# A change to a kernel

A Trainium2 kernel in Tile. Each change is traced through the code before it is run; then its result is given, and at the end why.

## The inputs

From the reference program:

~~~python
D_MODEL = 1024
BATCH = 1
SEQ = 256
DEPTH = 2
CTX_LEN = 256
GRID_W = 64
Q_BLOCK = 128
ROPE_THETA = 10000.0
NORM_EPS = 1e-6
HY_WIDTH = D_MODEL // 4
HY_SHORT = 3
HY_EMB = 33
HY_FILTER_HIDDEN = 64
HY_FAST_DECAY = 0.3
HY_SLOW_DECAY = 1.5
HY_DECAY_TARGET = 1e-2
DIFF_HEADS = 4
DIFF_WIDTH = D_MODEL // 4
DIFF_V_DIM = DIFF_WIDTH // DIFF_HEADS
DIFF_QK_DIM = DIFF_V_DIM // 2
GQA_HEAD_DIM = 64
GQA_WIDTH = D_MODEL // 2
GQA_HEADS = GQA_WIDTH // GQA_HEAD_DIM
GQA_KV_HEADS = GQA_HEADS // 4
GQA_REP = GQA_HEADS // GQA_KV_HEADS
MIX_WIDTH = HY_WIDTH + DIFF_WIDTH + GQA_WIDTH
OFF_DQ = 3 * HY_WIDTH
OFF_DK = OFF_DQ + 2 * DIFF_HEADS * DIFF_QK_DIM
OFF_DV = OFF_DK + 2 * DIFF_HEADS * DIFF_QK_DIM
OFF_GQ = OFF_DV + DIFF_WIDTH
OFF_GK = OFF_GQ + GQA_WIDTH
OFF_GV = OFF_GK + GQA_KV_HEADS * GQA_HEAD_DIM
IN_COLS = OFF_GV + GQA_KV_HEADS * GQA_HEAD_DIM
IN_SPLITS = [OFF_DQ, OFF_DK, OFF_DV, OFF_GQ, OFF_GK, OFF_GV]
D_FF = 256 * math.ceil(8 * D_MODEL / 3 / 256)
~~~

The reference program's inputs, by name, type and shape:

~~~text
x: float32 [1, 256, 1024]
c: float32 [1, 1024]
ctx: float32 [1, 256, 1024]
c_ctx: float32 [1024]
w_ada: float32 [2, 1024, 6144]
b_ada: float32 [2, 6144]
g_mix: float32 [2, 1024]
g_ffn: float32 [2, 1024]
w_in: float32 [2, 1024, 2304]
w_out: float32 [2, 1024, 1024]
hy_conv_w: float32 [2, 3, 768]
hy_conv_b: float32 [2, 768]
hy_w1: float32 [2, 33, 64]
hy_b1: float32 [2, 64]
hy_w2: float32 [2, 64, 64]
hy_b2: float32 [2, 64]
hy_w3: float32 [2, 64, 512]
hy_freq: float32 [2, 64]
hy_skip: float32 [2, 256]
diff_lq1: float32 [2, 32]
diff_lk1: float32 [2, 32]
diff_lq2: float32 [2, 32]
diff_lk2: float32 [2, 32]
diff_subln: float32 [2, 64]
gqa_qnorm: float32 [2, 64]
gqa_knorm: float32 [2, 64]
ffn_wg: float32 [1, 1024, 2816]
ffn_wu: float32 [1, 1024, 2816]
ffn_wd: float32 [1, 2816, 1024]
moe_router: float32 [1, 1024, 8]
moe_wg: float32 [1, 8, 1024, 3584]
moe_wu: float32 [1, 8, 1024, 3584]
moe_wd: float32 [1, 8, 3584, 1024]
g_final: float32 [1024]
~~~

## The kernel

This version passes the check below. Parts that the changes do not touch are left out, as marked.

~~~python
import math
from contextlib import ExitStack
import numpy as np
import concourse.bass as bass
import concourse.tile as tile
from concourse import mybir
from concourse._compat import with_exitstack
F32 = mybir.dt.float32
F32R = mybir.dt.float32r
I32 = mybir.dt.int32
AF = mybir.ActivationFunctionType
OP = mybir.AluOpType
AX = mybir.AxisListType
PSUM = bass.MemoryType.PSUM
D = 1024
KC = D // 128
SEQ = 256
DEPTH = 2
HY = 256
DFF = 2816
NE = 8
DFFE = 3584
EPS = 1e-6
DH, DQK, DV = 4, 32, 64
GH, GKV, GD = 8, 2, 64
OFF_DQ, OFF_DK, OFF_DV, OFF_GQ, OFF_GK = 768, 1024, 1280, 1536, 2048
R_CW, R_CB, R_SKIP, R_SUB, R_B1, R_B2, R_FREQ, R_GM, R_GF, R_BA = 0, 18, 24, 26, 27, 28, 29, 30, 38, 46
R_ALL = 94
MAGIC = 12582912.0
TWO_PI_HI = 6.28125
TWO_PI_MID = float(np.float32(2 * math.pi - 6.28125))
TWO_PI_LO = float(np.float32(2 * math.pi - 6.28125 - np.float64(np.float32(2 * math.pi - 6.28125))))
PI_SAFE = 3.1415925
CAPS = [192, 160, 96, 96, 64, 64, 64, 32]
COLS = [(0, 0, 0, "B"), (128, 1, 0, "B"), (256, 0, 128, "A"), (320, 4, 0, "A"), (384, 5, 0, "A"), (448, 6, 0, "A"),
        (512, 1, 128, "C"), (544, 2, 0, "C"), (576, 2, 32, "C"), (608, 2, 64, "C"), (640, 3, 0, "C"), (672, 3, 32, "C"),
        (704, 3, 64, "C"), (736, 7, 0, "C")]
WIDE = {"B": 128, "A": 64, "C": 32}
RAW = 16
UPS = [(0, 1024), (1024, 1024), (2048, 1024), (3072, 512)]
@with_exitstack
def trunk(ctx: ExitStack, tc: tile.TileContext, I, out, dbg=None):
    nc = tc.nc
    V, S, G, PE = nc.vector, nc.scalar, nc.gpsimd, nc.tensor
    def show(name, ap):
        if dbg is not None and name in dbg:
            nc.sync.dma_start(dbg[name], ap)
    def show4(name, aps):
        if dbg is not None and name in dbg:
            for t, ap in enumerate(aps):
                nc.sync.dma_start(dbg[name][:, t], ap)
    dr = ctx.enter_context(tc.tile_pool(name="spill", bufs=1, space=bass.MemoryType.DRAM))
    kq = ctx.enter_context(tc.tile_pool(name="keep", bufs=1))
    pa = ExitStack()
    kp = pa.enter_context(tc.tile_pool(name="consts", bufs=1))
    psum = pa.enter_context(tc.tile_pool(name="psum", bufs=2, space=PSUM))
    def bank(group, dt=F32):
        return psum.tile([128, 512], dt, name="ps" + group, tag=group, bufs=4 if group == "a" else 2)
    def run(g):
        for _ in g:
            pass
    def merge(*streams):
        done = [0] * len(streams)
        while True:
            left = [(done[j] / n, j) for j, (_, n) in enumerate(streams) if done[j] < n]
            if not left:
                break
            j = min(left)[1]
            next(streams[j][0], None)
            done[j] += 1
        for g, _ in streams:
            run(g)
    def chain(*gens):
        for g in gens:
            yield from g
    def fr(ap):
        return ap.bitcast(F32)
    rows = kp.tile([128, 2, 128], F32, name="rows")
    S.dma_start(rows, I["p_rows"].rearrange("l r c -> r l c"))
    kc1 = kp.tile([128, 386], F32, name="kc1")
    S.dma_start(kc1, I["k_one"])
    sel = kc1[:, 128:386]
    ident = kq.tile([128, 128], F32, name="ident")
    V.tensor_copy(ident, kc1[:, 0:128])
    identr = kq.tile([128, 128], F32R, name="identr")
    V.tensor_copy(identr, kc1[:, 0:128])
    nhalf = kq.tile([128, 16], F32, name="nhalf")
    V.memset(nhalf, -0.5)
    cst = kp.tile([128, KC, 32], F32, name="cst")
    V.memset(cst, 0.0)
    rT, gn, lam = [], [], []
    for i in range(DEPTH):
        rT.append(kp.tile([128, 128], F32, name=f"rT{i}"))
# ... lines 94 to 98 left out
    vecs = kp.tile([128, 2, 256], F32, name="vecs")
    rope = kp.tile([128, 2, 192], F32, name="rope")
    def head_params():
        nc.sync.dma_start(vecs, I["p_vecs"].rearrange("(o l) c -> o l c", o=1).to_broadcast([128, 2, 256]))
        nc.sync.dma_start(rope, I["k_rope"].rearrange("(t p) c -> p t c", p=128))
        for i in range(DEPTH):
            V.tensor_scalar(vecs[:, i, 0:64], vecs[:, i, 0:64], -GD ** -0.5, None, op0=OP.mult)
            gn.append(vecs[:, i, 0:128].rearrange("p (a d) -> p a d", a=2))
            lam.append(kp.tile([128, 1], F32, name=f"lam{i}"))
            ls = kp.tile([128, 2], F32, name="ls", bufs=2)
# ... lines 109 to 114 left out
    C4 = [kp.tile([128, 2, 2, 256], F32R, name=f"c4{j}") for j in range(2)]
    Hf = [None, None]
    def filters():
        with tc.tile_pool(name="flt", bufs=1) as fp:
            feat = fp.tile([33, 256], F32, name="feat")
            nc.sync.dma_start(feat, I["k_feat"])
            w1 = fp.tile([33, 2, 64], F32, name="w1")
            nc.sync.dma_start(w1, I["hy_w1"].rearrange("l k n -> k l n"))
            w2 = fp.tile([128, 128], F32, name="w2")
            V.memset(w2, 0.0)
            w3 = fp.tile([128, 512], F32, name="w3")
# ... lines 126 to 129 left out
            dec = fp.tile([128, 2, 512], F32, name="dec")
            nc.sync.dma_start(dec, I["k_dec"].rearrange("(t p) c -> p t c", p=128))
            dft = []
            for j in range(4):
                raw = wk.tile([128, 2, 256], F32, name="dftraw", tag="t2k", bufs=4)
                nc.sync.dma_start(raw, I["k_dft"][j].rearrange("(t p) k -> p t k", p=128))
                t = C4[j] if j < 2 else fp.tile([128, 2, 2, 256], F32R, name=f"dft{j}")
# ... lines 137 to 141 left out
            for w, r in ((w1.rearrange("k l n -> k (l n)"), R_B1), (w2, R_B2)):
                ps = bank("s")
                PE.matmul(ps[:, 0:256], w, a, start=True, stop=True)
                y = fp.tile([128, 256], F32, name="y", tag="hh")
                k = fp.tile([128, 256], F32, name="k", tag="hl")
# ... lines 147 to 150 left out
                for cc in (TWO_PI_HI, TWO_PI_MID, TWO_PI_LO):
                    V.scalar_tensor_tensor(y, k, -cc, y, op0=OP.mult, op1=OP.add)
                V.tensor_scalar(y, y, PI_SAFE, -PI_SAFE, op0=OP.min, op1=OP.max)
                a = fp.tile([128, 256], F32, name="a")
                S.activation(a, y, AF.Sin)
                yield
            for i in range(DEPTH):
                o = slice(64 * i, 64 * i + 64)
                hd = []
                for t in range(2):
                    ps = bank("s")
                    PE.matmul(ps, a[o, 128 * t:128 * t + 128], w3[o], start=True, stop=True)
                    hd.append(fp.tile([128, 512], F32, name="hd", tag="hd", bufs=2))
                    V.tensor_mul(hd[t], ps, dec[:, t])
                    yield
                Hf[i] = dr.tile([128, 2, 2, 256], F32, name=f"hf{i}")
                for j in range(2):
                    hs = fp.tile([128, 2, 256], F32, name="hs", tag="hs", bufs=2)
# ... lines 169 to 173 left out
                    hh = fp.tile([128, 2, 256], F32R, name="hh", tag="hh")
                    hl = fp.tile([128, 2, 256], F32R, name="hl", tag="hl")
# ... lines 176 to 178 left out
                    hf = fp.tile([128, 2, 256], F32, name="hf", tag="hs", bufs=2)
# ... lines 180 to 189 left out
    wp = pa.enter_context(tc.tile_pool(name="w", bufs=2))
    wk = pa.enter_context(tc.tile_pool(name="wk", bufs=2))
    up = pa.enter_context(tc.tile_pool(name="up", bufs=1))
    def wraw(src, a, b, pool=None, bufs=3):
        raw = (pool or wp).tile([128, a, b], F32, name="raw", tag="raw", bufs=bufs)
        nc.sync.dma_start(raw, src)
        return raw
    def wload(src, a, b, raw=None):
        raw = wraw(src, a, b) if raw is None else raw
        hi = wp.tile([128, a, b], F32R, name="whi", tag="whi")
        lo = wp.tile([128, a, b], F32R, name="wlo", tag="wlo")
        S.activation(hi, raw, AF.Copy)
        V.tensor_sub(lo, raw, fr(hi))
        return hi, lo
    def rows_k(w, c0, n, k0=0, k1=KC):
        return w[128 * k0:128 * k1, c0:c0 + n].rearrange("(k p) n -> p k n", p=128)
    def mm3(ps, l, r, first, last):
        PE.matmul(ps, l[0], r[0], start=first, stop=False)
        PE.matmul(ps, l[0], r[1], start=False, stop=False)
        PE.matmul(ps, l[1], r[0], start=False, stop=last)
    held, ada_tag = {}, ["t"]
    def ada_part(i, v, *pool, hbs=(0, 1)):
        if (i, v) not in held:
            held[i, v] = wk.tile([128, D], F32, name="adp", tag="adp", bufs=2)
# ... lines 214 to 225 left out
    def ada_cols(i, v, r=None, *pool, hbs=(0, 1)):
        yield from ada_part(i, v, *pool, hbs=hbs)
        adp = held.pop((i, v)) if 1 in hbs else held[i, v]
        ps = bank("t")
        k0, k1 = 4 * hbs[0], 4 * hbs[-1] + 4
        for k in range(k0, k1):
            PE.matmul(ps[:, 2 * k:2 * k + 2], adp[:, 128 * k:128 * k + 128], sel[:, 0:2], start=True, stop=True)
        if 0 in hbs:
            cols[i, v] = kp.tile([128, KC, 2], F32, name=f"col{i}{v}")
# ... lines 235 to 243 left out
    def ada_rows(i, v, dst):
        adp = held.pop((i, v))
        S.dma_start(adp[2:3], I["b_ada"][i:i + 1, D * v:D * v + D])
        for hb in range(2):
            sl = slice(512 * hb, 512 * hb + 512)
            for s, d in enumerate(dst):
                ps = bank("t")
                PE.matmul(ps, sel[:, 2 + 128 * s:130 + 128 * s], adp[:, sl], start=True, stop=True)
                S.activation(d[:, sl], ps, AF.Copy)
    def ada_sum(i, v, n, then, *args):
        acc = [wk.tile([128, D], F32, name="acc", tag="aTl" if s else "aTh") for s in range(n)]
        for k in range(KC):
            for hb in range(2):
                sl = slice(512 * hb, 512 * hb + 512)
                raw = wk.tile([128, 512], F32, name="raw", tag="t2k", bufs=4)
                c0 = D * v + 512 * hb
                nc.sync.dma_start(raw, I["w_ada"][i, 128 * k:128 * k + 128, c0:c0 + 512])
                for s, a in enumerate(acc):
                    c = cst[:, k, s:s + 1]
                    if k == 0:
# ... lines 264 to 269 left out
    def sum_cols(i, v, acc, ones, r=None):
        n = len(acc)
        ps = bank("t")
        for k in range(KC):
# ... lines 274 to 276 left out
        cols[i, v] = kp.tile([128, KC, n], F32, name=f"col{i}{v}")
# ... lines 278 to 283 left out
    def sum_rows(i, v, acc, ones, dst):
        for hb in range(2):
            sl = slice(512 * hb, 512 * hb + 512)
            row = wk.tile([1, 512], F32, name="brow", tag="t2k", bufs=4)
            S.dma_start(row, I["b_ada"][i:i + 1, D * v + 512 * hb:D * v + 512 * hb + 512])
            for a, d in zip(acc, dst):
                V.tensor_add(a[0:1, sl], a[0:1, sl], row)
                ps = bank("t")
                PE.matmul(ps, ones, a[:, sl], start=True, stop=True)
                S.activation(d[:, sl], ps, AF.Copy)
    def load_x(s):
        xs = [wk.tile([128, D], F32, name="xn", tag="aTl" if s else "aTh") for _ in range(2)]
        for t in range(2):
            nc.sync.dma_start(xs[t], I["ctx" if s else "x"][0, 128 * t:128 * t + 128])
        return xs
    def normed(H, s, xs=None):
        ss = wk.tile([128, 2, 2], F32, name="ss", tag="ss", bufs=2)
        rs = wk.tile([128, 2], F32, name="rs", tag="rs", bufs=2)
        if xs is None:
            srcs = H[2 * s:2 * s + 2]
            xs = [wk.tile([128, D], F32, name="xn", tag="aTl" if s else "aTh") for _ in range(2)]
        else:
            srcs = xs
        for hb in range(2):
            for t in range(2):
                sq = wk.tile([128, 512], F32, name="sq", tag="e", bufs=5)
# ... lines 310 to 316 left out
    def turn_x(xs, k2):
        ps = bank("ts"[k2 % 2])
        for kk in range(2):
            for t in range(2):
                k = 2 * k2 + kk
                PE.transpose(ps[:, 256 * kk + 128 * t:256 * kk + 128 * t + 128], xs[t][:, 128 * k:128 * k + 128], ident)
        return ps
    def modulate(s, ps, k2, col_a, col_b, uh, ul):
        tk = slice(256 * s, 256 * s + 256)
        u = wk.tile([128, 2, 256], F32, name="u", tag="t2k", bufs=4)
        for kk in range(2):
            k = 2 * k2 + kk
            S.activation(u[:, kk], ps[:, 256 * kk:256 * kk + 256], AF.Identity, bias=col_b[:, k, s:s + 1],
                         scale=col_a[:, k, s:s + 1])
        V.tensor_copy(uh[:, 2 * k2:2 * k2 + 2, tk], u)
        V.tensor_sub(ul[:, 2 * k2:2 * k2 + 2, tk], u, fr(uh[:, 2 * k2:2 * k2 + 2, tk]))
    def norm_T(col_a, col_b, uh, ul, xss):
        for s, xs in enumerate(xss):
            for k2 in range(KC // 2):
                modulate(s, turn_x(xs, k2), k2, col_a, col_b, uh, ul)
    def xblock(u, w, c0, n, tiles, take, pst=None, done=0):
        uh, ul = u
        kc = 1024 // n
        pst = pst or {}
        for k0 in range(done, KC, kc):
            hi, lo = wload(rows_k(w, c0, n, k0, k0 + kc), kc, n)
            for t, a, b in tiles:
# ... lines 344 to 354 left out
    def rope_apply(src, nm, half, c, s, tag):
        w = 2 * half
        t1 = wk.tile([128, nm, w], F32, name="t1", tag=tag, bufs=2)
        t2 = wk.tile([128, nm, w], F32, name="t2", tag=tag + "b", bufs=1)
        V.tensor_mul(t1, src, c[:, None, :].to_broadcast([128, nm, w]))
        for j in range(2):
            V.tensor_mul(t2[:, :, j * half:(j + 1) * half], src[:, :, (1 - j) * half:(2 - j) * half],
                         s[:, None, j * half:(j + 1) * half].to_broadcast([128, nm, half]))
        V.tensor_add(t1, t1, t2)
        return t1
    evac_n = [0]
    def evac(dst, src):
        evac_n[0] += 1
        if evac_n[0] % 2:
            S.activation(dst, src, AF.Copy)
        else:
            V.tensor_copy(dst, src)
    def softmax_block(ps, n, e, ssum):
        nm = wk.tile([128, 1], F32, name="nm", tag="nm", bufs=4)
        V.tensor_reduce(nm, ps[:, 0:n], axis=AX.X, op=OP.min)
        S.activation(e[:, 0:n], ps[:, 0:n], AF.Exp, bias=nm, scale=-1.0, accum_out=ssum)
    pair = {}
    def half_of(tag):
        if tag in pair:
            return pair.pop(tag)
        t = wk.tile([128, 2, 4, 128], F32, name="two", tag=tag, bufs=2)
        pair[tag] = t[:, 1]
        return t[:, 0]
    def to_keys(a, nk):
        ps = bank("t")
        for c in range(nk):
            PE.transpose(ps[:, 128 * c:128 * c + 128], a[:, 128 * c:128 * c + 128], ident)
        at = half_of("aTh")
        evac(at[:, 0:nk], ps[:, 0:128 * nk].rearrange("p (c q) -> p c q", q=128))
        return at
    blocks = [0]
    def etile():
        blocks[0] += 1
        if blocks[0] % 9 < 5:
            return wk.tile([128, 512], F32, name="e", tag="e", bufs=5)
        return half_of("aTl").rearrange("p c q -> p (c q)")
    def staged(units, lags, *stages):
        for n in range(len(units) + lags[-1]):
            for j, f in reversed(list(zip(lags, stages))):
                if 0 <= n - j < len(units):
                    f(*units[n - j])
            yield
    def keys_of(s):
        return (0, 4) if s == 0 else (2, 2)
    def mixer(i, u, streams, pools, begun, first, extra):
# ... lines 405 to 408 left out
        def take_dqk(t, ps):
# ... lines 410 to 414 left out
            st = wk.tile([128, 16, 3, 32], F32R, name="st", tag="st", bufs=1)
# ... lines 416 to 430 left out
        def take_dv(t, ps):
            evac(dv[:, t], ps[:, 0:256])
        dqk = xblock(u, w, OFF_DQ, 512, [(t, 0 if t < nq else 256, 512) for t in range(4)], take_dqk, begun, 4 if begun else 0)
        ap_ = pools("mix")
        qT = ap_.tile([96, 8, ntok], F32R, name="qT", tag="X1")
        kT = ap_.tile([96, 8, 512], F32R, name="kT", tag="X2")
        dv = ap_.tile([128, 4, 256], F32, name="dv", tag="vh")
# ... lines 438 to 440 left out
        od = ap_l.tile([128, 2 * streams, 256], F32, name="od", tag="od")
        E, SM, AT, PV = {}, {}, {}, {}
        def values(ps, h, at, v, kt0, nk):
            for c in range(nk):
                PE.matmul(ps[:, 64 * h:64 * h + 64], at[:, c], v[:, kt0 + c], start=(c == 0), stop=(c == nk - 1))
        def d_scores(s, qt, h):
            kt0, nk = keys_of(s)
            n, q0 = 128 * nk, 256 * s + 128 * qt
            if h == 0:
                SM[s, qt] = wk.tile([128, 2, DH], F32, name="sm", tag="sm", bufs=2)
# ... lines 451 to 459 left out
        def d_weights(s, qt, h):
            n = 128 * keys_of(s)[1]
            es, sm = E.pop((s, qt, h)), SM[s, qt]
            r = wk.tile([128, 1], F32, name="smr", tag="smr", bufs=2)
            V.reciprocal(r, sm[:, 1, h:h + 1])
            V.scalar_tensor_tensor(r, r, lam[i], sm[:, 0, h:h + 1], op0=OP.mult, op1=OP.mult)
            V.scalar_tensor_tensor(es[0][:, 0:n], es[1][:, 0:n], r, es[0][:, 0:n], op0=OP.mult, op1=OP.add)
            E[s, qt, h] = es[0]
        def d_turn(s, qt, h):
            AT[s, qt, h] = to_keys(E.pop((s, qt, h)), keys_of(s)[1])
        def d_values(s, qt, h):
            if h == 0:
                PV[s, qt] = bank("a")
            ps = PV[s, qt]
            values(ps, h, AT.pop((s, qt, h)), dv[:, :, 64 * h:64 * h + 64], *keys_of(s))
            if h == DH - 1:
                sm = SM[s, qt][:, 0]
                V.reciprocal(sm, sm)
                V.tensor_mul(od[:, 2 * s + qt].rearrange("p (h d) -> p h d", d=DV),
                             ps[:, 0:256].rearrange("p (h d) -> p h d", d=DV),
                             sm[:, :, None].to_broadcast([128, DH, DV]))
        d_units = [(s, qt, h) for s in range(streams) for qt in range(2) for h in range(DH)]
        d_attn = staged(d_units, (0, 1, 2, 3), d_scores, d_weights, d_turn, d_values)
        keys = (ap_l if streams == 2 else hp).tile([128, 2, GKV, 512], F32R, name="keys",
                                                   tag="keys" if streams == 2 else "H1")
        kg, kgl = keys[:, 0], keys[:, 1]
        gv = ap_l.tile([128, 4, GKV * GD], F32, name="gv", tag="gv")
        gt_ = [None, None]
        qg = []
        for j in range(2):
            tab = wk.tile([128, 2, 2, GD], F32, name="tab", tag=f"tab{j}", bufs=1)
# ... lines 491 to 497 left out
        def head_norm(src, nh, t, j):
            sq = wk.tile([128, nh, GD], F32, name="hsq", tag="t2k", bufs=4)
            ss = wk.tile([128, nh], F32, name="hss", tag=f"hss{j}", bufs=2)
            rs = wk.tile([128, nh], F32, name="hrs", tag=f"hrs{j}", bufs=2)
# ... lines 502 to 507 left out
            else:
                r = wk.tile([128, nh, GD], F32, name="r", tag="rp", bufs=2)
# ... lines 510 to 512 left out
        def take_gq(g):
            def take(t, ps):
                r = head_norm(ps[:, 0:256].rearrange("p (h d) -> p h d", d=GD), 4, t, 0)
                st = wk.tile([128, 4, 2, GD], F32R, name="gst", tag="e", bufs=5)
                S.activation(st[:, :, 0], r, AF.Copy)
                V.tensor_sub(st[:, :, 1], r, fr(st[:, :, 0]))
                sf = st.rearrange("p h a d -> p h (a d)")
                ps = bank("t", F32R)
                for m in range(4):
                    PE.transpose(ps[:, 128 * m:128 * m + 128], sf[:, m], identr)
                evac(qg[0][:, 4 * g:4 * g + 4, 128 * t:128 * t + 128], fr(ps).rearrange("p (m q) -> p m q", q=128))
            return take
        def take_gkv(t, ps):
            r = head_norm(ps[:, 0:128].rearrange("p (h d) -> p h d", d=GD), GKV, t, 1)
            st = wk.tile([128, 2, GKV, 2, GD], F32R, name="kst", tag="kst", bufs=2)
# ... lines 528 to 538 left out
        x0 = ap_l.tile([128, 2, ntok], F32, name="x0", tag="x0")
        vv = ap_l.tile([128, 2, ntok], F32, name="vv", tag="vv")
        def short_conv(ct, ps, dst):
            r = rT[i]
            S.activation(dst, ps, AF.Identity, bias=r[:, R_CB + ct:R_CB + ct + 1],
                         scale=r[:, R_CW + 6 + ct:R_CW + 7 + ct])
            d3 = dst.rearrange("p (s t) -> p s t", t=256)
            p3 = ps.rearrange("p (s t) -> p s t", t=256)
            V.scalar_tensor_tensor(d3[:, :, 1:256], p3[:, :, 0:255], r[:, R_CW + ct:R_CW + ct + 1],
                                   d3[:, :, 1:256], op0=OP.mult, op1=OP.add)
            V.scalar_tensor_tensor(d3[:, :, 0:255], p3[:, :, 1:256], r[:, R_CW + 12 + ct:R_CW + 13 + ct],
                                   d3[:, :, 0:255], op0=OP.mult, op1=OP.add)
        def hy_blocks():
            for grp in (2, 1, 0):
# ... lines 553 to 562 left out
                for j in range(2):
# ... lines 564 to 566 left out
                    elif grp == 1:
                        x1 = wk.tile([128, 512], F32, name="x1", tag="t2k", bufs=4)
# ... lines 569 to 577 left out
        qg.append(ap_.tile([128, GH, ntok], F32R, name="qg", tag="X1"))
        for g in range(2):
            run(xblock(u, w, OFF_GQ + 256 * g, 256, [(t, 0, 256) for t in range(nq)], take_gq(g)))
        yh = up.tile([128, KC, ntok], F32R, name="yh", tag="uh")
        yl = up.tile([128, KC, ntok], F32R, name="yl", tag="ul")
        def split_y(c, src):
            S.activation(yh[:, c], src, AF.Copy)
            V.tensor_sub(yl[:, c], src, fr(yh[:, c]))
        def g_scores(s, qt, h):
            kt0, nk = keys_of(s)
            n, q0, g = 128 * nk, 256 * s + 128 * qt, h // 4
            keys = slice(128 * kt0, 128 * kt0 + n)
            if h == 0:
                SM[s, qt] = wk.tile([128, GH], F32, name="sm1", tag="sm", bufs=2)
            ps = bank("s")
            PE.matmul(ps[:, 0:n], qg[0][:, h, q0:q0 + 128], kg[:, g, keys], start=True, stop=False)
            PE.matmul(ps[:, 0:n], qg[0][:, h, q0:q0 + 128], kgl[:, g, keys], start=False, stop=True)
            e = wk.tile([128, 512], F32, name="e", tag="e", bufs=5)
            softmax_block(ps, n, e, SM[s, qt][:, h:h + 1])
            E[s, qt, h] = e
        def g_turn(s, qt, h):
            e, nk = E.pop((s, qt, h)), keys_of(s)[1]
            if h % 4 == 0:
                AT[s, qt, h // 4] = [wk.tile([128, 4, 2, 128], F32, name="two", tag=tag, bufs=2) for tag in ("aTh", "aTl")]
            ps = bank("t")
            for c in range(nk):
                PE.transpose(ps[:, 128 * c:128 * c + 128], e[:, 128 * c:128 * c + 128], ident)
            evac(AT[s, qt, h // 4][h % 2][:, 0:nk, h % 4 // 2], ps[:, 0:128 * nk].rearrange("p (c q) -> p c q", q=128))
        def g_values(s, qt, h):
            if h % 4 < 3:
                return
            if h == 3:
                PV[s, qt] = bank("a")
            g, at = h // 4, AT.pop((s, qt, h // 4))
            kt0, nk = keys_of(s)
            for c in range(nk):
                for p in range(2):
                    PE.matmul(PV[s, qt][64 * p:64 * p + 64, 256 * g:256 * g + 256], gv[:, kt0 + c, GD * g:GD * g + GD],
                              at[p][:, c], start=(c == 0), stop=(c == nk - 1), tile_position=(0, 64 * p),
                              skip_group_check=True)
        def g_finish(s, qt, h):
# ... lines 619 to 622 left out
            rb = wk.tile([128, GH, GD], F32, name="rb", tag="t2k", bufs=4)
# ... lines 624 to 628 left out
            rt = wk.tile([128, 512], F32, name="rt", tag="t2k", bufs=4)
# ... lines 630 to 637 left out
        hfs = ap_.tile([128, 2, 2, 256], F32, name="hfs", tag="vh")
        G.dma_start(hfs, Hf[i])
        def hy_conv():
            vt = [p.tile([128, 2, streams, 256], F32R, name=f"vt{a}", tag=t)
# ... lines 642 to 652 left out
            Y = ap_.tile([128, 2, 2, 2, ntok], F32R, name="Y", tag="X2")
            for kt in range(2):
# ... lines 655 to 664 left out
                for o, (a, b) in enumerate(((hr, hi_), (hi_, hr))):
                    t = [wk.tile([128, streams, 256], F32, name="pt", tag="t2k", bufs=4) for _ in range(2)]
# ... lines 667 to 676 left out
            for ct in range(2):
# ... lines 678 to 684 left out
                yt = wk.tile([128, 512], F32, name="yt", tag="t2k", bufs=4)
# ... lines 686 to 690 left out
        def diff_norm():
            on = wk.tile([128, 4, 256], F32, name="on", tag="st", bufs=1)
            for t in range(nq):
                p3 = od[:, t].rearrange("p (h d) -> p h d", d=64)
                sq = wk.tile([128, DH, 64], F32, name="dsq", tag="t2k", bufs=4)
                ss = wk.tile([128, DH], F32, name="dss", tag="dss", bufs=2)
                rs = wk.tile([128, DH], F32, name="drs", tag="drs", bufs=2)
# ... lines 698 to 704 left out
            for c in range(2):
# ... lines 706 to 708 left out
                yt = wk.tile([128, 512], F32, name="yt", tag="t2k", bufs=4)
# ... lines 710 to 733 left out
    def residual(ps, t, hb, gate, H):
        sl = slice(512 * hb, 512 * hb + 512)
        tmp = wk.tile([128, 512], F32, name="tmp", tag="t2k", bufs=4)
        V.tensor_mul(tmp, ps, gate[:, sl])
        V.tensor_add(H[t][:, sl], H[t][:, sl], tmp)
    def dense_ffn(u, gate, H, ap_):
        FT = DFF // 128
        half = FT // 2
        for fh in range(2):
            hh = ap_.tile([128, half, 512], F32R, name="hh", tag="hh")
            hl = ap_.tile([128, half, 512], F32R, name="hl", tag="hl")
            for f0 in range(0, half, 2):
# ... lines 746 to 759 left out
                for j in range(nf):
                    pg, pu = pst[j]
                    sg = wk.tile([128, 512], F32, name="sg", tag="t2k", bufs=4)
# ... lines 763 to 766 left out
            for hb in range(2):
                pst = [bank(g) for g in "stst"]
                for f0 in range(0, half, 2):
                    nf = min(2, half - f0)
                    r0 = 128 * (fh * half + f0)
                    hi, lo = wload(I["ffn_wd"][0][r0:r0 + 128 * nf, 512 * hb:512 * hb + 512]
# ... lines 773 to 781 left out
    def new_u():
        uh = up.tile([128, KC, 512], F32R, name="uh", tag="uh")
        ul = up.tile([128, KC, 512], F32R, name="ul", tag="ul")
        return uh, ul
    def gates(i, v, n, pool):
        gts = [pool.tile([128, D], F32, name="gt", tag=f"gt{s}") for s in range(n)]
        ada_rows(i, v, gts)
        return gts
    AP = 8
    def begin():
        pst = {t: bank("a") for t in range(4)}
        def products(ts, ws):
            for t in ts:
                tk = slice(128 * t, 128 * t + 128)
                for k in range(4):
                    hi, lo = [x[:, k % 2] for x in ws[k // 2]]
                    mm3(pst[t], (u[0][:, k, tk], u[1][:, k, tk]), (hi, lo), k == 0, False)
        ET = mybir.EngineType
        with tc.tile_pool(name="start", bufs=1) as stp, tc.manual_schedule(
                engines={ET.PE, ET.Activation, ET.DVE, ET.SP}):
            def ada(v, hb):
                run(ada_cols(0, v, R_GM if v else None, stp, 8, hbs=(hb,)))
            def mod(s, ps, k2):
                modulate(s, ps, k2, cols[0, 1], cols[0, 0], *u)
# ... lines 806 to 828 left out
    H = hp = None
    for i in range(DEPTH):
# ... lines 831 to 838 left out
        with ExitStack() as mx:
            def pools(name):
                return mx.enter_context(tc.tile_pool(name=f"{name}{i}", bufs=1))
# ... lines 842 to 844 left out
        if H is None:
            hp = ctx.enter_context(tc.tile_pool(name="res", bufs=1, side="right"))
            H = []
            for j, nm in enumerate(("x", "ctx")):
                h = hp.tile([128, 2, D], F32, name="H", tag=f"H{j}")
                S.dma_start(h, I[nm].rearrange("o (t p) d -> p (o t) d", p=128))
                H += [h[:, 0], h[:, 1]]
        with tc.tile_pool(name=f"prj{i}", bufs=1) as gp:
            gt = [held.pop((i, 2))] if last else gates(i, 2, n, gp)
            run(project(y, I["w_out"][i], 2 * n, gt, H))
        show4(f"h{i}", H)
        if not last:
            u = new_u()
            norm_T(cols[i, 4], cols[i, 3], *u, [normed(H, s) for s in range(2)])
            with tc.tile_pool(name="ffn", bufs=1) as fp:
                gt = [fp.tile([128, D], F32, name="gt", tag=f"gt{s}") for s in range(n)]
                for v in (2, 5):
                    held[i + 1, v] = wk.tile([128, D], F32, name="adp", tag="adp", bufs=2)
                ones = fp.tile([128, 128], F32, name="ones")
# ... lines 864 to 874 left out
    ud = [dr.tile([128, KC, 256], F32, name=f"ud{a}") for a in range(2)]
    hd = dr.tile([128, 2, D], F32, name="hd")
# ... lines 877 to 880 left out
    mr = ctx.enter_context(tc.tile_pool(name="moer", bufs=1, side="right"))
    gtf = mr.tile([128, D], F32, name="gtf")
    with tc.tile_pool(name="route", bufs=1) as rp:
        krow = rp.tile([128, 392], F32, name="krow")
# ... lines 885 to 889 left out
        slot = krow[:, 200:392]
        ones = rp.tile([128, 128], F32, name="ones")
        V.memset(ones, 1.0)
        tri = rp.tile([128, 128], F32, name="tri")
        S.dma_start(tri, I["k_tri"])
        rw = rp.tile([128, KC, NE], F32, name="rw")
        S.dma_start(rw, I["moe_router"][0].rearrange("(k p) e -> p k e", p=128))
        rws = rp.tile([128, KC, 2, NE], F32R, name="rws")
# ... lines 898 to 904 left out
        lt = rp.tile([16, 256], F32, name="lt")
# ... lines 906 to 909 left out
        lp = rp.tile([128, 2, 2, NE], F32, name="lp")
        V.tensor_copy(lp.rearrange("p t a e -> p (t a e)"), ps[:, 0:32])
        lg = rp.tile([128, 2, NE], F32, name="lg")
        V.tensor_add(lg, lp[:, :, 0], lp[:, :, 1])
        S.activation(gtf, held.pop((i, 5)), AF.Copy)
        utok = [mr.tile([128, 2, D], F32R, name="utok", tag="hA", bufs=2), hp.tile([128, 2, D], F32R, name="utok", tag="H1")]
        for a in range(2):
# ... lines 917 to 922 left out
        def place(val, n, name):
# ... lines 924 to 926 left out
            gt1 = rp.tile(sh, F32, name=name + "_gt")
            eq1 = rp.tile(sh, F32, name=name + "_eq")
            pl = rp.tile([128, n, NE], F32, name=name + "_pl")
# ... lines 930 to 935 left out
        mask = rp.tile([128, 2, NE], F32, name="mask")
        V.tensor_scalar(mask, place(lg, 2, "l"), 2.0, None, op0=OP.is_lt)
        lm = rp.tile([128, 2], F32, name="lm")
        V.reduce_max(lm, lg, axis=AX.X)
        ge = rp.tile([128, 2, NE], F32, name="ge")
# ... lines 941 to 943 left out
        gs = rp.tile([128, 2], F32, name="gsum")
        V.reduce_sum(gs, ge, axis=AX.X)
        V.reciprocal(gs, gs)
        gates_e = mr.tile([128, 2, NE], F32, name="gates_e")
# ... lines 948 to 954 left out
        cnt = rp.tile([128, 1, NE], F32, name="cnt")
        V.tensor_copy(cnt[:, 0], pc[:, 0:8])
        pos = rp.tile([128, 2, NE], F32, name="pos")
        V.scalar_tensor_tensor(pos, mask, -1000.0, pc[:, 8:24].rearrange("p (t e) -> p t e", e=8), op0=OP.mult,
                               op1=OP.add)
        perm = rp.tile([128, NE, NE], F32, name="perm")
        V.tensor_tensor(perm, place(cnt, 1, "c")[:, 0, None, :].to_broadcast([128, NE, NE]), rr, op=OP.is_equal)
        def permuted(val, n, dst):
            sh = [128, n, NE, NE]
            tmp = rp.tile(sh, F32, name="ptmp", bufs=2)
            V.tensor_mul(tmp, val[:, :, None, :].to_broadcast(sh), perm[:, None].to_broadcast(sh))
            V.reduce_sum(dst, tmp, axis=AX.X)
        cs = rp.tile([128, 1, NE], F32, name="cs")
        permuted(cnt, 1, cs)
        ov = rp.tile([128, NE], F32, name="ov")
        V.tensor_tensor(ov, cs[:, 0], capr, op=OP.is_gt)
        ctl = rp.tile([128, 9], F32, name="ctl")
        V.reduce_sum(ctl[:, 8:9], ov, axis=AX.X)
        et = rp.tile([128, NE, NE], F32, name="et")
        V.tensor_mul(et, perm, ee)
        V.reduce_sum(ctl[:, 0:8], et, axis=AX.X)
        ctli = mr.tile([128, 9], I32, name="ctli")
        V.tensor_copy(ctli, ctl)
        posr = rp.tile([128, 2, NE], F32, name="posr")
        permuted(pos, 2, posr)
        gates_r = mr.tile([128, 2, NE], F32, name="gates_r")
        permuted(gates_e, 2, gates_r)
        pick = mr.tile([128, 2, 768], F32R, name="pick")
# ... lines 983 to 990 left out
    def ex(r):
        if r not in ids:
            v = nc.values_load(ctli[0:1, r:r + 1], engines=[mybir.EngineType.SP], min_val=0, max_val=NE - 1)
            ids[r] = bass.ds(v, 1)
        return ids[r]
    pm = ctx.enter_context(ExitStack())
    rawp = pm.enter_context(tc.tile_pool(name="raws", bufs=RAW))
    mp = pm.enter_context(tc.tile_pool(name="moe", bufs=1))
    mps = pm.enter_context(tc.tile_pool(name="mps", bufs=4, space=PSUM))
    def mbank(tag, dt=F32):
        return mps.tile([128, 512], dt, name="m" + tag, tag=tag, bufs={"b": 3, "a": 3, "q": 2}[tag])
    def load_raw(src, a, b):
        raw = rawp.tile([128, a, b], F32, name="raw", tag="raw")
        nc.sync.dma_start(raw, src)
        return raw
    newest = [None]
    def split_w(raw, a, b):
        hi = mp.tile([128, a, b], F32R, name="whi", tag="whi", bufs=2)
        lo = mp.tile([128, a, b], F32R, name="wlo", tag="wlo", bufs=2)
        S.activation(hi, raw, AF.Copy)
        newest[0] = V.tensor_sub(lo, raw, fr(hi))
        return hi, lo
    def mload(src, a, b):
        return split_w(load_raw(src, a, b), a, b)
    def wblock(w, e, r0, nr, c0, ncol):
        src = w[0][e, r0:r0 + nr, c0:c0 + ncol]
        return src.rearrange("o (k p) n -> p (o k) n", p=128)
    WG, WU, WD = I["moe_wg"], I["moe_wu"], I["moe_wd"]
    NF = DFFE // 128
    xs, acc = {}, []
    units = {r: [] for r in range(NE)}
    for c0, r, _, kind in COLS:
        u = units[r]
        if kind == "C" and u and u[-1][0] == "C" and len(u[-1]) == 2:
            u[-1] += (c0,)
        else:
# ... lines 1027 to 1029 left out
    def after(n, fn, *args):
        due.setdefault(now[0] + n, []).append((fn, args))
    def drive(rounds):
        flat = [(n, s) for n, rnd in enumerate(rounds) for s in rnd]
        raws, tiles, ahead = {}, {}, [0, 0]
        def load(upto):
            while ahead[0] < min(upto, len(flat)):
                raws[ahead[0]] = load_raw(flat[ahead[0]][1][1](), *flat[ahead[0]][1][2])
                ahead[0] += 1
        def split(rnd):
            while ahead[1] < len(flat) and flat[ahead[1]][0] <= rnd:
                s = flat[ahead[1]][1]
                load(ahead[1] + 1)
                raw = raws.pop(ahead[1])
                tiles[ahead[1]] = (raw,) + (split_w(raw, *s[2]) if s[3] else ())
                ahead[1] += 1
        load(RAW)
        first_tokens()
        split(0)
        n = 0
        with tc.manual_schedule(engines={mybir.EngineType.PE}):
            old = []
            for r, rnd in enumerate(rounds):
                for s, t in old:
                    s[3](t)
                old = [(s, tiles[n + i]) for i, s in enumerate(rnd) if s[3]]
                for i, s in enumerate(rnd):
                    if s[4]:
                        s[4](tiles[n + i])
                    tiles.pop(n + i)
                n += len(rnd)
                split(r + 1)
                load(n + RAW)
                for fn, args in due.pop(now[0], []):
                    fn(*args)
                now[0] += 1
                if r == len(rounds) - 3:
                    places(rnd[-1][0])
                    fin.append(Final())
            while due:
                now[0] = min(due)
                for fn, args in due.pop(now[0]):
                    fn(*args)
    def beside(main, others, tail):
        out, j, n = [], 0, len(main) // 2
        for i in range(n):
            upto = (i + 1) * (len(others) - tail) // n
            out.append(main[2 * i:2 * i + 2] + others[j:upto])
            j = upto
        while j < len(others):
            out.append(others[j:j + 4])
            j += 4
        return out
    def weave(*streams):
        out, done = [], [0] * len(streams)
        total = [sum(map(len, g)) * (1 if i else 0.8) for i, g in enumerate(streams)]
        while any(streams):
            j = min((done[j] / total[j], j) for j in range(len(streams)) if streams[j])[1]
            g = streams[j].pop(0)
            done[j] += len(g)
            out += g
        return out
    def gather(c0, n, dst):
        for k in range(KC):
            ps = mbank("b")
            for a in range(2):
                o = ps[:, n * a:n * a + n] if len(dst) > 1 else ps[:, 0:n]
                for t in range(2):
                    PE.matmul(o, utok[a][:, t, 128 * k:128 * k + 128], pick[:, t, c0:c0 + n],
                              start=(t == 0 and (len(dst) > 1 or a == 0)), stop=(t == 1 and (len(dst) > 1 or a == 1)))
            if len(dst) > 1:
                for j, x in enumerate(dst):
                    evac(x[:, k], ps.rearrange("p (a s) -> p a s", a=2)[:, :, 128 * j:128 * j + 128])
            else:
                evac(dst[0][:, k], ps[:, 0:n])
    def mm_few(o, n, xs_, w, first, last):
        for j, x in enumerate(xs_):
            s = x.shape[1]
            for h in range(128 // s):
                PE.matmul(o[s * h:s * h + s, n * j:n * j + n], x, w[:, n * h:n * h + n], start=first and j == 0, stop=last,
                          tile_position=(0, s * h), skip_group_check=True)
    def products(r, dense, few, load, shape):
        fns = [fn if any((u[0] == "B") == (fn is dense) for u in units[r]) else None for fn in (dense, few)]
        return r, load, shape, *fns
    def up(r, fb):
# ... lines 1115 to 1118 left out
        def step(j, k0):
            first, last = k0 == 0, k0 + kn == KC
            def dense(wt):
# ... lines 1122 to 1125 left out
                for i in range(kn):
                    k = k0 + i
                    for h, oh in enumerate(o):
                        cs = slice(512 * h, 512 * h + 512)
                        mm3(oh, (x[:, k, 0], x[:, k, 1]), (wt[1][:, i, cs], wt[2][:, i, cs]), first and i == 0,
# ... lines 1131 to 1133 left out
            def few(wt):
                for u in units[r]:
                    if u[0] != "B":
                        if first:
                            bk[u] = [mbank(ring)]
                        for i in range(kn):
                            mm_few(bk[u][0], width * WIDE[u[0]] // 128, [x[:, k0 + i] for x in xs[u]], wt[0][:, i],
                                   first and i == 0, last and i == kn - 1)
                        if last:
                            activate(u, r, fb, j, bk[u])
# ... lines 1144 to 1146 left out
    def activate(u, r, fb, j, o):
        w = UPS[fb][1] * WIDE[u[0]] // 128 * (len(u) - 1)
        if j == 0:
            n = 8 * WIDE[u[0]] * (len(u) - 1)
            half[u] = mp.tile([128, n], F32, name="sg", tag={1024: "big", 512: "sgA", 256: "sgC"}[n],
                              bufs=2 if n == 1024 else 3)
        sg = half[u]
        for h, oh in enumerate(o):
            n = min(512, w - 512 * h)
            s = sg[:, 512 * h:512 * h + n]
            if j == 0:
# ... lines 1158 to 1161 left out
    def turn(u, r, fb, h, s):
        q = mbank("q")
        n = s.shape[1] // 128
        for c in range(n):
            PE.transpose(q[:, 128 * c:128 * c + 128], s[:, 128 * c:128 * c + 128], ident)
        w, m = WIDE[u[0]], len(u) - 1
        f0, g, n = UPS[fb][0] // 128, 128 // w, n // m
        for j in range(m):
            q4 = q[:, 128 * n * j:128 * n * j + 128 * n].rearrange("p (c s) -> p c s", s=128)
            if u[0] == "B":
                if h == 0:
                    hB[r, fb] = mp.tile([128, UPS[fb][1] // 128, 128], F32, name="hB", tag="hB" if fb < 3 else "hB3",
                                        bufs=3 if fb < 3 else 1)
                evac(hB[r, fb][:, 4 * h:4 * h + n], q4)
            else:
                if fb == 0 and j == 0:
                    hF[u] = mr.tile([128, NF, m, w], F32, name="hF", tag="hA" if m * w == 64 else "hC",
# ... lines 1179 to 1181 left out
    def down(r):
        o, cut = {}, {}
        ring = "b" if units[r][0][0] == "B" else "a"
        def step(f):
            first, last = f == 0, f == NF - 1
            def dense(wt):
# ... lines 1188 to 1191 left out
                if f % 2 == 0:
                    s = mp.tile([128, 2, 2, 128], F32R, name="stB", tag="stB", bufs=2)
# ... lines 1194 to 1197 left out
                s = cut[0]
                for h, oh in enumerate(o[u]):
                    cs = slice(512 * h, 512 * h + 512)
                    mm3(oh, (s[:, 0, f % 2], s[:, 1, f % 2]), (wt[1][:, 0, cs], wt[2][:, 0, cs]), first, last)
# ... lines 1202 to 1204 left out
            def few(wt):
                for u in units[r]:
                    if u[0] != "B":
                        if first:
                            o[u] = [mbank(ring)]
                        mm_few(o[u][0], 8 * WIDE[u[0]], [hF[u][:, f, j] for j in range(len(u) - 1)], wt[0][:, 0],
                               first, last)
                        if last:
                            take(u, o[u])
                if last and units[r][0][0] != "B":
                    after(0, finish, r)
# ... lines 1216 to 1218 left out
    def take(u, o):
        ys[u] = []
        n = min(512, 8 * WIDE[u[0]] * (len(u) - 1))
        for ob in o:
            tag = "big" if u[0] == "B" else "yA" if n == 512 else "yC"
            y = mp.tile([128, 2, n], F32R, name="y" + u[0], tag=tag, bufs=1 if tag == "yA" else 2)
            src = ob[:, 0:n]
            if fin:
                src = mp.tile([128, n], F32, name="yg", tag="sgA", bufs=3)
# ... lines 1228 to 1232 left out
    def places(r):
        for u in units[r]:
            w = WIDE[u[0]]
            for j, c0 in enumerate(u[1:]):
                if u[0] == "B":
                    pds = [pick[:, t, c0:c0 + 128] for t in range(2)]
                else:
                    g = 128 // w
                    pd = mp.tile([128, 2, g, w], F32R, name="pd", tag="pt")
# ... lines 1242 to 1246 left out
                p = mp.tile([128, 2, 128], F32R, name="pt" + u[0], tag="ptF", bufs=6)
                evac(p, fr(q[:, 0:256]).rearrange("p (t s) -> p t s", s=128))
                pts[u, j] = p
    def finish(r):
        if not fin:
            places(r)
        n = 256 if any(u[0] == "C" for u in units[r]) else 512
        cells = [(c0, t) for c0 in range(0, D, n) for t in range(2)]
        for j, (c0, t) in enumerate(sorted(cells, key=lambda x: x[1]) if fin else cells):
            after(1 + j // 2, scatter, r, t, c0, n)
    fin = []
    def scatter(r, t, c0, n):
        o = mbank("q")[:, 0:n]
        ops = []
        for u in units[r]:
            w = WIDE[u[0]]
            for j in range(len(u) - 1):
                for a in range(2):
                    if u[0] == "B":
                        ops.append((pts[u, j][:, t], ys[u][c0 // 512][:, a, c0 % 512:c0 % 512 + n]))
                    else:
                        q, i = divmod(c0, 8 * w)
                        i += 8 * w * j
                        ops.append((pts[u, j][w * q:w * q + w, t], ys[u][0][w * q:w * q + w, a, i:i + n]))
        for j, (l, m) in enumerate(ops):
            PE.matmul(o, l, m, start=(j == 0), stop=(j == len(ops) - 1))
        sl = acc[0][:, t, c0:c0 + n]
        g = gates_r[:, t, r:r + 1]
        if not fin:
            V.scalar_tensor_tensor(sl, o, g, sl, op0=OP.mult, op1=OP.add)
        else:
            with tc.issue_after(newest[0].ins):
                sl = fin[0].o[t][:, c0:c0 + n]
                V.scalar_tensor_tensor(sl, o, g, sl, op0=OP.mult, op1=OP.add)
                fin[0].add(t, c0 // 512)
    def whole(r):
        return [g for fb in range(len(UPS)) for g in up(r, fb)] + down(r)
    def flat(groups):
        return [s for g in groups for s in g]
    class Final:
        def __init__(self):
            self.gf = mp.tile([128, D], F32, name="gf", tag="xB")
            nc.sync.dma_start(self.gf, I["g_final"].rearrange("(o d) -> o d", o=1).to_broadcast([128, D]))
            fo = hp.tile([128, 2, D], F32, name="fo", tag="H0")
            nc.sync.dma_start(fo, hd)
            self.o = [fo[:, t] for t in range(2)]
            self.sq = mp.tile([128, 512], F32, name="fsq", tag="sgA", bufs=3)
            self.ss = mp.tile([128, 2, 3], F32, name="fss", tag="fss")
            self.gy = mp.tile([128, 512], F32, name="gy", tag="sgA", bufs=3)
# ... lines 1296 to 1300 left out
        def add(self, t, hb):
            o = self.o[t][:, 512 * hb:512 * hb + 512]
            S.activation(self.sq, o, AF.Square, accum_out=self.ss[:, t, hb:hb + 1])
            (V if hb else G).tensor_mul(o, o, self.gf[:, 512 * hb:512 * hb + 512])
            if hb == 1:
                o, ss = self.o[t], self.ss[:, t]
                V.tensor_add(ss[:, 2:3], ss[:, 0:1], ss[:, 1:2])
                V.tensor_scalar(ss[:, 2:3], ss[:, 2:3], 1.0 / D, EPS, op0=OP.mult, op1=OP.add)
                G.tensor_tensor(ss[:, 2:3], ss[:, 2:3], nhalf[:, 0:1], op=OP.pow)
                V.tensor_scalar(o[:, 0:512], o[:, 0:512], ss[:, 2:3], None, op0=OP.mult)
                S.activation(o[:, 512:1024], o[:, 512:1024], AF.Copy, scale=ss[:, 2:3])
                nc.sync.dma_start(out[0, 128 * t:128 * t + 128], o)
    def first_tokens():
        xB = [mp.tile([128, KC, 2, 128], F32R, name="xB", tag="xB"),
              hp.tile([128, KC, 2, 128], F32R, name="xB", tag="H0")]
        gather(0, 256, xB)
        xF = mp.tile([128, KC, 512], F32, name="xF", tag="xF")
        gather(256, 512, [xF])
        for r in range(NE):
            for u in units[r]:
                w = WIDE[u[0]]
                xs[u] = xB[u[1] // 128] if u[0] == "B" else [xF[:, :, c0 - 256:c0 - 256 + w] for c0 in u[1:]]
        acc.append(hp.tile([128, 2, D], F32, name="acc", tag="H1"))
        G.memset(acc[0], 0.0)
    drive(beside(flat(whole(1) + whole(0)), weave(whole(7), whole(2) + whole(3)) + flat(whole(4) + whole(5) + whole(6)),
                 32))
    flag = nc.values_load(ctli[0:1, 8:9], min_val=0, max_val=NE)
    with tc.If(flag > 0):
        G.memset(acc[0], 0.0)
        uT = [mp.tile([128, KC, 256], F32R, name=f"uT{a}", tag=("xB", "xF")[a]) for a in range(2)]
        for a in range(2):
            for kh in range(2):
                raw = rawp.tile([128, 4, 256], F32, name="raw", tag="raw")
                nc.sync.dma_start(raw, ud[a][:, 4 * kh:4 * kh + 4])
                S.activation(uT[a][:, 4 * kh:4 * kh + 4], raw, AF.Copy)
        for e in range(NE):
            es = slice(e, e + 1)
            d = [[mbank("b"), mbank("ba"[t])] for t in range(2)]
            for fb in range(DFFE // 256):
                hh = mp.tile([128, 2, 256], F32R, name="hh", tag="big", bufs=2)
                hl = mp.tile([128, 2, 256], F32R, name="hl", tag="big", bufs=2)
                sg = mp.tile([128, 512], F32, name="sgf", tag="sgA", bufs=3)
                for a, w in enumerate((WG, WU)):
                    ps = [mbank("a")[:, 0:256] for _ in range(2)]
                    for kh in range(2):
# ... lines 1346 to 1427 left out
_INS = ["x", "ctx", "w_ada", "b_ada", "w_in", "w_out", "hy_w1", "hy_w2", "hy_w3", "ffn_wg", "ffn_wu", "ffn_wd",
        "moe_router", "moe_wg", "moe_wu", "moe_wd", "g_final"]
def kernel(**inputs):
# ... lines 1431 to 1433 left out
    arrays, I = {}, {}
# ... lines 1435 to 1437 left out
    for n, a in data.items():
        arrays[f"in_{n}_dram"] = a
        I[n] = nc.dram_tensor(f"in_{n}_dram", a.shape, mybir.dt.from_np(a.dtype), kind="ExternalInput").ap()
    out = nc.dram_tensor("out_0_dram", (1, SEQ, D), F32, kind="ExternalOutput").ap()
# ... lines 1442 to 1446 left out
~~~

## The check

Each version is built for the chip and then run in the instruction-level simulator with its race detector on. The run must end, and the outputs must be finite and agree with the reference within bounds. A version can fail by a data race, a semaphore race, a deadlock, NaN or inf, wrong values, a read of memory that it has not written, or a refusal by the build. The simulator fills memory that was never written with NaN and refuses most reads of bytes that still belong to an earlier tile. Tile gives a tile its slot at its first write; tiles of one tag take their slots in the order in which the code first writes them, while other ready work may be reordered; a deadlock over slots is found when the kernel is built.

## Change 1, to the kernel above

~~~diff
--- before.py
+++ after.py
@@ -1080,15 +1080,10 @@
             out.append(others[j:j + 4])
             j += 4
         return out
-    def weave(*streams):
-        out, done = [], [0] * len(streams)
-        total = [sum(map(len, g)) * (1 if i else 0.8) for i, g in enumerate(streams)]
-        while any(streams):
-            j = min((done[j] / total[j], j) for j in range(len(streams)) if streams[j])[1]
-            g = streams[j].pop(0)
-            done[j] += len(g)
-            out += g
-        return out
+    def even(main, *others):
+        n = len(main) // 2
+        return [main[2 * i:2 * i + 2] + [s for o in others for s in o[len(o) // n * i:len(o) // n * (i + 1)]]
+                for i in range(n)]
     def gather(c0, n, dst):
         for k in range(KC):
             ps = mbank("b")
@@ -1322,8 +1317,8 @@
                 xs[u] = xB[u[1] // 128] if u[0] == "B" else [xF[:, :, c0 - 256:c0 - 256 + w] for c0 in u[1:]]
         acc.append(hp.tile([128, 2, D], F32, name="acc", tag="H1"))
         G.memset(acc[0], 0.0)
-    drive(beside(flat(whole(1) + whole(0)), weave(whole(7), whole(2) + whole(3)) + flat(whole(4) + whole(5) + whole(6)),
-                 32))
+    drive(even(flat(whole(1)), flat(whole(2) + whole(3)), flat(whole(7)))
+          + beside(flat(whole(0)), flat(whole(4) + whole(5) + whole(6)), 32))
     flag = nc.values_load(ctli[0:1, 8:9], min_val=0, max_val=NE)
     with tc.If(flag > 0):
         G.memset(acc[0], 0.0)
~~~

### Trace

1. The diff, in order.
   - Hunk 1 removes `weave` and adds `even`, a pure Python list builder. It touches no memory itself. It decides the order in which `drive` meets the steps, and so the slot order of tags `raw`, `whi`, `wlo`, `sgA`, `sgC`, `yA`, `yC`, `ptF`, `hA`, `hC` and of the PSUM rings `a`, `b`, `q`.
   - Hunk 2 replaces the `drive(...)` argument. Expert 1 now runs beside experts 2+3 and 7 through `even`; expert 0 runs beside 4, 5 and 6 through `beside`.

2. Step counts. The body of `up` is partly left out, but all experts share `UPS` and `NF`, so every `flat(whole(r))` has one length L. With `NF = 28` down steps, and 16+16+16+8 up steps if a step carries 1024 columns in all, L = 84. In `even`, n = 42, the 2+3 stream gives 168 // 42 = 4 steps per round and expert 7 gives 84 // 42 = 2. For any even L the quotients stay 4 and 2, so no step is dropped. Trip 0 takes e1[0:2], e23[0:4], e7[0:2]. Trip 20 ends expert 2. Trip 41 takes e1[82:84], e23[164:168], e7[82:84], so experts 1, 3 and 7 all end in the same round.

3. The second half. `beside` with 84 and 252 gives 42 rounds with 220 other steps, then 8 rounds of 4. Total rounds 42 + 42 + 8 = 92, the same as before (84 + 8). `rnd[-1][0]` at round 89 is still expert 6. No difference in the tail.

4. Raw slots: do rounds of eight overrun `RAW = 16`? `load(n + RAW)` runs after round r has been traced, and n is then the start of round r+1. Slots needed: 8 for round r+1 and 8 for round r+2. Round r's raws were read by `few`, which runs in that round, and by `split_w`, traced earlier. The delayed `dense` prints only `wt[1]` and `wt[2]` as its operands. Sixteen suffice; closed as far as the printed lines go.

5. PSUM ring "a", three banks. Do the now interleaved groups fit? Assuming the left-out ring choice in `up` matches the one printed in `down` (`ring = "b" if units[r][0][0] == "B" else "a"`), expert 2 or 3 has two units, `("C", c, c)` and `("C", c)`, hence two open banks. Expert 7 has one. Sum 3, exactly the ring. A new group of expert 2 waits only for the evacuation of its own previous banks, which PE has already finished. Closed on count, with no spare.

6. Gate tiles. `sg` of 256 columns goes to "sgC" with 3 slots: expert 1's C unit, expert 7's, and the single unit of expert 2 or 3. Three are live together, again exactly the count. The lag to `turn` stands in left-out lines, so tightness across successive blocks is not settled here.

7. `hF` tiles. Tag "hA" holds one pair unit of expert 2, then 3; "hC" holds experts 1, 7 and the single unit of 2 or 3. The removed `weave` also kept 7 alive beside 2 and 3 while expert 1 ran, so the number of simultaneous holders does not obviously grow. The slot count of "hC" is left out.

8. Output tiles. `take` prints `n = min(512, 8 * WIDE[u[0]] * (len(u) - 1))`, `tag = "big" if u[0] == "B" else "yA" if n == 512 else "yC"` and `bufs=1 if tag == "yA" else 2`. A single C unit has n = 256 and so goes to "yC", which has two slots. Such units: `("C",512)` of expert 1, `("C",608)` of 2, `("C",704)` of 3, `("C",736)` of 7.
   Expert 2 ends in round 20 with nobody else ending, so one slot is used there and is released by its scatters long before round 41.

9. Round 41: can three "yC" tiles be required at once? The steps go e1, e1, e3 ×4, e7 ×2, and `few` is called in that round (`if s[4]: s[4](tiles[n + i])`).
   - e1's last step: `take(("C",512))` writes yC tile 1.
   - e3's last step: `take` of the pair writes the one yA, `take(("C",704))` writes yC tile 2, then `after(0, finish, 3)`.
   - e7's last step: `take(("C",736))` needs yC tile 3, then `after(0, finish, 7)`.
   Tile 3 must wait for tile 1 or 2 to be released, that is, for the last scatter matmul reading it.

10. When are those scatters on PE? At the end of round 41, `finish(3)` has a C unit, so n = 256, 8 cells, and `after(1 + j // 2, scatter, ...)` puts two in each of rounds 42, 43, 44, 45. `finish(7)` does the same, queued behind. So PE order in round 42 is: scatter(3) ×2, scatter(7) ×2; then round 43, and so on. scatter(3) in round 45 is the last reader of tile 2. Tile 1 belongs to expert 1, whose dense product is deferred to round 42 (`old` holds s[3]); its scatter reads both B and C results in one accumulation, and the B result is produced only in round 42. Its own last cells therefore also lie after round 42's first scatters of 7.

11. Can the order bend? The loop stands under `tc.manual_schedule(engines={mybir.EngineType.PE})`, so PE keeps code order. The first scatter(7), in round 42, takes `ys[u][0]`, which is tile 3, as its moving operand. Tile 3 has no slot until scatter(3) of round 45, or the end of expert 1's scatters, has run. Both stand behind scatter(7) on the same in-order PE stream. The Trainium skill's PSUM page says matmuls start and complete in program order, with only weight loads pulled ahead, so the array offers no way past. The writer of tile 3 on ACT or DVE waits for PE, and PE waits for that writer: a cycle.

12. Did the removed code have the same collision? `weave` weighted its first stream by 0.8, so expert 7 came to its end well before expert 3. The main stream reached expert 1's end at about other-step 236 of 252. Expert 7's yC was then free, and only experts 1 and 3 competed for the two slots. The new equal division removes that spacing. This resolves why two slots sufficed.

13. Weighing. No data race or wrong operand came up; the steps are the same products in another order. Rings "a" and "sgC" are filled exactly. Tag "yC" is one slot short in round 41, on the fixed PE order, so the cycle does not depend on timing. It is expected when the kernel is built, as a deadlock over slots, before any value is computed.

Verdict before the run: it deadlocks (chance of passing: 5 in 100).

### Result

The version deadlocked.

~~~text
DeadlockException: Deadlock detected!
Tile yC_13355 (needed by I-13356, InstActivation from kernel.py::1224) is waiting for a slot of tag 'yC' (without tag= or offset=, a tile's tag is its name) of pool 'moe' (bufs=2); all of that tag's slots are held by yC_13290, yC_13344.
Tile pd_14536 (needed by I-14537, InstTensorCopy from kernel.py::1237) is waiting for a slot of tag 'pt' of pool 'moe' (bufs=1); all of that tag's slots are held by pd_13498.
Tile whi_13447 (needed by I-13449, InstActivation from kernel.py::1010) is waiting for a slot of tag 'whi' (without tag= or offset=, a tile's tag is its name) of pool 'moe' (bufs=2); all of that tag's slots are held by whi_13358, whi_13362.
Tile raw_13544 (needed by I-13545, InstDMACopy from kernel.py::1004) is waiting for a slot of tag 'raw' (without tag= or offset=, a tile's tag is its name) of pool 'raws' (bufs=16); all of that tag's slots are held by raw_13265, raw_13366, raw_13368, raw_13370, raw_13372, raw_13374, raw_13376, raw_13378, raw_13380, raw_13455, raw_13457, raw_13459, raw_13461, raw_13463, raw_13465, raw_13467.
Tile gf_16201 (needed by I-16202, InstDMACopy from kernel.py::1284) is waiting for a slot of tag 'xB' of pool 'moe' (bufs=1); all of that tag's slots are held by xB_8323.
If the tiles on a line above must be live at the same time, raise bufs= for their tag or give some of them another tag.
  line 1437, in kernel: with tile.TileContext(nc) as tc:
~~~

## Trying a fix

Steps 8 to 11 found it. The message's `yC_13355`, wanted at line 1224, is expert 7's output in round 41; `yC_13290` and `yC_13344`, likely those of experts 1 and 3, fill `bufs=2`. The equal division in `even` aligned the endings. Expert 7 has to end earlier.

~~~diff
--- before.py
+++ after.py
@@ -1083,5 +1083,5 @@
     def even(main, *others):
         n = len(main) // 2
-        return [main[2 * i:2 * i + 2] + [s for o in others for s in o[len(o) // n * i:len(o) // n * (i + 1)]]
+        return [main[2 * i:2 * i + 2] + [s for o, k in others for s in o[k * i:k * (i + 1)]]
                 for i in range(n)]
     def gather(c0, n, dst):
@@ -1318,5 +1318,5 @@
         acc.append(hp.tile([128, 2, D], F32, name="acc", tag="H1"))
         G.memset(acc[0], 0.0)
-    drive(even(flat(whole(1)), flat(whole(2) + whole(3)), flat(whole(7)))
+    drive(even(flat(whole(1)), (flat(whole(2) + whole(3)), 4), (flat(whole(7)), 3))
           + beside(flat(whole(0)), flat(whole(4) + whole(5) + whole(6)), 32))
     flag = nc.values_load(ctli[0:1, 8:9], min_val=0, max_val=NE)
~~~

With the trace's 84 steps, expert 7 ends in round 27 and scatters in 28 to 31. Expert 2 has released its `yC` by then, and only experts 1 and 3 need slots in round 41. No memory is added. Rounds of nine still fit 16 raw slots, since item i-16 lies in an earlier round. Ring "a" and `sgC` stay exactly full; left-out lags and lines are the risk, though expert 7 still runs slower than expert 2. Chance of passing: 85 in 100.

The patched version passed the check.

The run confirms the staggered ending: with expert 7 at three steps per round, the build finds no slot cycle and the check passes; the patched version was not run on a chip. It cures the fault for the check and gives up the equal pace of expert 7, which no longer runs beside rounds 28 to 41. "Expert 7 has to end earlier" is too strong: an end some rounds later would also part the tiles.

## Why change 1 failed

The rule, stated with the check, is that a tile needs a free slot at its first write. It follows that a reader of the waiting tile, on an engine with a fixed order, may not stand ahead of the reads on that engine that must free its slot. Before the change, `weave` with its factor 0.8 ended expert 7 two rounds before expert 1 and five before expert 3, so its output tile and scatters came ahead of theirs.

On a chip. The build stops while the instructions are being ordered, so no program exists and nothing reaches a chip.

The trace in hindsight. The forecast before the run was right. Step 9 found the third "yC" tile, and steps 10 and 11 closed the cycle.

Step 12 is false in its reason for "expert 7 came to its end well before expert 3", and too early in "Expert 7's yC was then free". The 0.8 shrinks expert 7's total to 67.2, so its ratio rises faster and `min` picks it less. But `weave` takes whole groups: expert 7 has done all 84 steps when experts 2 and 3 have done 140, and ends at other-step 224, in round 39; expert 3 ends at step 252, in round 44. Its tile came before the others, and its last scatters, in round 43, released it before expert 3's end. The patched version parts the endings the same way, with expert 7 first, only earlier.

Steps 2, 5, 6 and 7 leaned on left-out lines, as did expert 1's finish in step 10. The message reports slots alone.

To carry over. When steps of several streams are re-interleaved, list which streams now end in one round, or within the few rounds for which an output tile stays live, and count the output tiles of each tag live together against its `bufs`. Then check whether the consumers that free a slot stand, in the fixed engine order, behind a consumer that needs one.
